# A change to a kernel

A Trainium2 kernel in raw Bass. Each change is traced through the code before it is run; then its result is given, and at the end why.

## The inputs

From the reference program:

~~~python
D_MODEL = 1024
BATCH = 1
SEQ = 512
DEPTH = 1
N_HEADS = 8
HEAD_DIM = 64
ATTN_WIDTH = N_HEADS * HEAD_DIM
KV_RANK = 128
IDX_HEADS = 8
IDX_DIM = 64
TOPK_MAX = 256
Q_BLOCK = 128
CHUNK = 128
GMLP_GROUPS = 4
GMLP_GROUP_DIM = 128
GMLP_WIDTH = GMLP_GROUPS * GMLP_GROUP_DIM
NUM_BUCKETS = 32
MAX_DISTANCE = 128
N_GROUPS = 4
EXPERTS_PER_GROUP = 8
N_EXPERTS = N_GROUPS * EXPERTS_PER_GROUP
TOP_K_INNER = 2
D_FF_EXPERT = 256
EPS = 1e-6
IN_SIZES = (ATTN_WIDTH, KV_RANK, IDX_HEADS * IDX_DIM, IDX_DIM, IDX_HEADS, GMLP_WIDTH, GMLP_WIDTH, D_MODEL, D_MODEL)
IN_COLS = ATTN_WIDTH + KV_RANK + IDX_HEADS * IDX_DIM + IDX_DIM + IDX_HEADS + 2 * GMLP_WIDTH + 2 * D_MODEL
DEPTH_2 = 2
N_HEADS_2 = 16
ATTN_WIDTH_2 = N_HEADS_2 * HEAD_DIM
DILATED_PATTERNS = ((128, 1), (512, 4), (2048, 16))
N_GROUPS_2 = len(DILATED_PATTERNS)
FOX_Q_BLOCK = 128
ROT_DIM = HEAD_DIM // 4
ROPE_THETA = 500000.0
D_FF = -(-8 * D_MODEL // (3 * 256)) * 256
RMS_EPS = 1e-6
NEG_INF = -1e30
def setup_inputs(seed=0):
    out = dict(first_inputs(seed))
    for name, value in second_inputs(seed + 1).items():
        if name != "x":
            out[name + "_2"] = value
    return out
def setup_inputs(seed=0):
    import zlib
    import numpy as np
    out = dict(_drawn_inputs(seed))
    spreads = {}
    factors = {'kv_norm_g': 4.367,
     'ln_v_g': 8.0,
     'ln_v_b': 5.228,
     'b_spatial': 8.0,
     'norm1_g': 3.17,
     'router_expert_b': 2.69,
     'final_norm_g': 4.301,
     'a_norm_2': 8.0,
     'b_norm_2': 6.675,
     'final_norm_2': 7.146,
     'ffn_norm_2': 5.805}
    for name, (base, spread) in spreads.items():
        noise = np.random.default_rng([zlib.crc32(name.encode()), seed]).standard_normal(out[name].shape)
        drawn = base * np.exp(spread * noise) if base else spread * noise
        out[name] = __import__('jax').numpy.asarray(drawn.astype(out[name].dtype))
    for name, factor in factors.items():
        out[name] = (out[name] * factor).astype(out[name].dtype)
    return out
~~~

## The kernel

This version passes the check below. Parts that the changes do not touch are left out, as marked.

~~~python
import concourse.bass as bass
from concourse import mybir
from contextlib import ExitStack
F32 = mybir.dt.float32
F32R = mybir.dt.float32r
I32 = mybir.dt.int32
ALU = mybir.AluOpType
ACT = mybir.ActivationFunctionType
AXX = mybir.AxisListType.X
P = 128
T = 512
NT = T // P
D = 1024
KD = D // P
HALF = 512
HH = 8
DH = 64
NE = 32
# ... lines 19 to 29 left out
R = 64
SLOTS = 50
TRIPS = SLOTS // 2 - 1
OOB = 4096
C_IDENT = 0
# ... lines 35 to 42 left out
C_SLOT = 1544
C_COS = C_SLOT + R
C_SIN = C_COS + 128
C_COLS = C_SIN + 128
# ... lines 47 to 49 left out
B_DIL = 25
B_AOUT = 61
B_FFN = [65, 83]
B_FOX = 67
# ... lines 54 to 58 left out
FF_ORDER = []
# ... lines 60 to 80 left out
def two_blocks_kernel(nc, a):
    ctx = ExitStack()
    def at(name, kb, shape, dt=F32):
        return nc.alloc_sbuf_tensor_at(name, shape, dt, offset=int((kb + 16) * 1024))
    X = at("X", 1, [P, NT, D])
    cst = at("cst", 17, [P, C_COLS])
    cursor = [33 * 1024 + 4 * C_COLS]
    def small(name, shape, dt=F32):
        size = 4
        for n in shape[1:]:
            size *= n
        t = nc.alloc_sbuf_tensor_at(name, shape, dt, offset=cursor[0])
        cursor[0] += -(-size // 32) * 32
        return t
# ... lines 95 to 99 left out
    eps_col = small("eps_col", [P, 1])
# ... lines 101 to 103 left out
    ss = small("ss", [P, NT])
# ... lines 105 to 108 left out
    gate_w = small("gate_w", [P, 2, NT])
    slot_rows = small("slot_rows", [R, SLOTS], I32)
    slot_expert = small("slot_expert", [1, SLOTS], I32)
    trips = small("trips", [1, 4], I32)
    rt_bias = small("rt_bias", [P, 36])
    gather_rows = small("gather_rows", [R, 2], I32)
    scatter_rows = small("scatter_rows", [R, 2], I32)
    w_idx = small("w_idx", [P, NT, HH])
    kvg = small("kvg", [P, 1])
    nmx = small("nmx", [P, 32])
    rsum = small("rsum", [P, 32])
    rinv = small("rinv", [P, 32])
# ... lines 121 to 126 stand in the diff
    top = small("top", [P, HH])
    mw = small("mw", [P, 3, HH])
    ms_w = small("ms_w", [P, 3, HH])
    mtot = small("mtot", [P, HH])
    assert cursor[0] <= 45 * 1024
    raw = at("raw", 29, [P, 2, 2048])
    w_high = at("w_high", 45, [P, 2, 2048], F32R)
    w_low = at("w_low", 61, [P, 2, 2048], F32R)
    h_high = at("h_high", 77, [P, KD, T], F32R)
    h_low = at("h_low", 93, [P, KD, T], F32R)
    AR = 109
# ... lines 138 to 172 left out
    g_wide = at("g_wide", AR + 72, [P, D])
    rt_raw = at("rt_raw", AR + 76, [P, KD, 36])
    rt_g = at("rt_g", AR + 77.25, [P, KD, 36])
    x_turn = at("x_turn", 93, [P, KD, T])
# ... lines 177 to 189 stand in the diff
    more_wide = at("more_wide", 98.25, [NE, P])
    logit = at("logit", AR + 24, [P, NT, 36])
    r1 = at("r1", AR + 24.75, [P, NT, NE])
    r2 = at("r2", AR + 24.75, [P, 2 * NT, NE])
    pick = at("pick", AR + 25.75, [P, 2, NT, NE])
    both = at("both", AR + 26.75, [P, NT, NE], F32R)
# ... lines 196 to 198 left out
    slotf = at("slotf", AR + 29.75, [1, SLOTS - NE, NE])
# ... lines 200 to 210 left out
    xg = at("xg", 29, [R, 2, D])
# ... lines 212 to 214 left out
    sg = at("sg", AR + 85, [R, FE])
    he = at("he", AR + 86, [R, FE])
    het = at("het", AR + 87, [P, 2, R])
# ... lines 218 to 223 stand in the diff
    dkT = at("dkT", AR + 24, [P, 4, T])
    o_st = at("o_st", AR + 32, [P, NT, HALF])
    dV = at("dV", AR + 64, [P, 2, NT, HALF])
# ... lines 227 to 243 left out
    part = at("part", AR + 91, [P, 2, 3, T // 2])
# ... lines 245 to 263 left out
    d_y = nc.dram_tensor("d_y", [2 * T, D], F32, kind="Internal").ap()
# ... lines 265 to 267 left out
    bank = [ctx.enter_context(nc.psum_tensor(f"bank{i}", [P, 512], F32)) for i in range(8)]
    G = bank[0:4]
    TB = bank[4:6]
    SB = bank[6:8]
# ... lines 272 to 274 left out
    ident = cst[:, C_IDENT:C_IDENT + P]
    ones = cst[:, C_ONES:C_ONES + P]
    def sem(name):
        return ctx.enter_context(nc.semaphore(name))
# ... lines 279 to 291 left out
    high_done = sem("high_done")
    low_done = sem("low_done")
    block_used = sem("block_used")
    phase_done = sem("phase_done")
# ... lines 296 to 343 left out
    rows_stored = sem("rows_stored")
# ... lines 345 to 366 left out
    m_scat0 = sem("m_scat0")
    m_scat1 = sem("m_scat1")
    m_turned = sem("m_turned")
    m_xt = sem("m_xt")
    m_het = sem("m_het")
# ... lines 372 to 374 left out
    m_he_turned = sem("m_he_turned")
    m_down = sem("m_down")
    m_y = sem("m_y")
# ... lines 378 to 383 stand in the diff
    dl_evac = sem("dl_evac")
    dl_rot = sem("dl_rot")
    dl_stored0 = sem("dl_stored0")
# ... lines 387 to 459 left out
    TURNS_AFTER = {9: (0, 2), 10: (1, 2), 11: (1, 2)}
    LAST_TURNS_AFTER = {9: (0, 3), 10: (2, 3)}
# ... lines 462 to 472 left out
    AO_FILL += [("last", 0, 0), ("tile", 1), ("last", 1, 0), ("last", 0, 1), ("tile", 2), ("last", 1, 1),
                ("last", 0, 2), ("tile", 3), ("last", 1, 2), ("last", 0, 3), ("last", 1, 3)]
# ... lines 475 to 485 left out
    def ring_place(l, e):
        s = (e + 4 * (B_FFN[l] % 2)) % 8
        cols = slice(512 * (s % 4), 512 * (s % 4) + 512)
# ... lines 489 to 521 left out
    Y_COLS = [slice(0, 256), slice(256, 512), slice(512, D)]
# ... lines 523 to 527 left out
    def _(sp):
        def load(n, slot, pieces):
            if not isinstance(n, int) or n >= 2:
                sp.wait_ge(low_done, n - 1)
# ... lines 532 to 544 left out
        for t in range(NT):
            sp.dma_start(X[:, t, :], a["x"][0, t * P:(t + 1) * P, :]).then_inc(part_loaded[t], 16)
        sp.dma_start(cst[:, 0:P], a["table"][:, 0:P]).then_inc(ident_loaded, 16)
# ... lines 548 to 550 left out
        sp.dma_start(cst[:, P:C_COLS], a["table"][:, P:C_COLS]).then_inc(cst_loaded, 16)
# ... lines 552 to 575 left out
        with sp.Fori(0, 4) as i:
            for c in range(2):
                n = B_GATES + 2 * i + c
                slot = (B_GATES + c) % 2
                dst = shaped(raw, slot, 8)
                src = by_k(w_in)
# ... lines 582 to 589 stand in the diff
            for i in range(2):
                load_wide(B_WOUT + 2 * half + i, a["w_out"][0], 4 * i, 512 * half)
            if half == 0:
                sp.wait_ge(pj_out, 12)
                sp.dma_start(X[:, :, :], a["x"][0].rearrange("(t p) d -> p t d", p=P)).then_inc(x_again, 16)
        def expert(w, e, inner):
            return a[w][0, bass.ds(e, 1), :, :].rearrange("o (p k) n -> p (o k) n", p=P) if inner == KD else \
# ... lines 597 to 619 left out
        for t in range(NT):
            sp.wait_ge(nm_rows, NT + t + 1)
            for k in range(2):
                sp.dma_start(d_rows[k * T + t * P:k * T + (t + 1) * P, :], xn[:, t, :]).then_inc(rows_stored, 16)
# ... lines 624 to 636 left out
        def next_down(j, b):
            e = slot_of(j)
            sp.wait_ge(m_down, j - 1)
            down(w_ring[b], e, m_dn[b])
        sp.wait_ge(rt_tables, 1)
        n_less = sp.value_load(trips[0:1, 1:2], min_val=NE // 2 - 1, max_val=TRIPS - 1)
        n_less2 = sp.value_load(trips[0:1, 2:3], min_val=NE // 2 - 2, max_val=TRIPS - 2)
        next_up(3, 1)
        next_up(4, 0)
        sp.wait_ge(m_down, 1)
        sp.dma_start(gw1[:, :], a["final_norm_g"].partition_broadcast(P)).then_inc(gains_loaded, 16)
        with sp.Fori(2, n_less) as i:
            next_down(2 * i - 1, 1)
            next_up(2 * i + 1, 1)
            next_down(2 * i, 0)
            next_up(2 * i + 2, 0)
        next_down(2 * n_less2 + 1, 1)
# ... lines 654 to 662 stand in the diff
                sp.dma_start(y_in[:, k, :, cols], d_y[k * T:(k + 1) * T, cols].rearrange("(t p) n -> p t n", p=P))\
                  .then_inc(landed, 16)
        def dil_block(v, kind, kh):
            load_wide(B_DIL + (v * 3 + kind) * 2 + kh, a["a_w_in_2"][0], 4 * kh,
                      3 * D * group_of(v) + kind * D + HALF * (v // 3))
# ... lines 668 to 685 left out
        for v in range(6):
            for kind in range(3):
                for kh in range(2):
                    if v or kind:
                        dil_block(v, kind, kh)
                    if v == 0 and kind == 2 and kh == 0:
                        sp.wait_ge(dl_out, NT)
                        sp.dma_start(X[:, :, :], xn[:, :, :]).then_inc(x_again, 16)
# ... lines 694 to 705 left out
        def ffn_loads(l):
# ... lines 707 to 713 left out
            for u, (kind, p) in enumerate(FF_LOADS):
                if u == 0:
                    sp.wait_ge(phase_done, 3 * (10 if l == 0 else 13))
                elif u < 3:
                    sp.wait_ge(low_done, n0 + u)
# ... lines 719 to 729 left out
                if l == 0 and u == 6:
                    sp.wait_ge(dl_rot, 12)
                    sp.dma_start(fw_raw[:, :, :], by_k(w_b)[:, :, 3 * D:3 * D + 16]).then_inc(fo_loaded, 16)
# ... lines 733 to 768 left out
    def _(pe):
        def phase_mark():
            pe.drain().then_inc(phase_done, 1)
        def phase_end(k):
            phase_mark()
            pe.wait_ge(phase_done, 3 * k)
# ... lines 775 to 790 left out
        def block_ready(n):
            pe.wait_ge(low_done, n + 1)
        def keep_clock(n, place=SB[1], cols=512):
            for _ in range(n):
                pe.matmul(place[:, 0:cols], ident, cst[:, 0:cols], start=True, stop=True)
# ... lines 796 to 804 left out
        def first_turns(rows, ready, clock=True):
            for m in range(chunk[0], chunk[0] + 2):
                if m >= 2:
                    pe.wait_ge(turn_free, m - 1)
            for tiles in (range(NT - 1), range(NT - 1, NT)):
                ready(tiles[-1] + 1)
                for c in range(2):
                    for t in tiles:
                        last = pe.transpose(TB[(chunk[0] + c) % 2][:, t * P:(t + 1) * P],
                                            rows[:, t, c * P:(c + 1) * P], ident)
                    if t == NT - 1:
                        last.then_inc(turned, 1)
                if clock:
                    keep_clock(1, cols=256 if len(tiles) > 1 else 512)
            chunk[0] += 2
# ... lines 820 to 866 left out
        def tall(n, j0, before=None):
# ... lines 868 to 916 left out
        def index_scores(unit):
# ... lines 918 to 921 left out
            out, cols, k = SB[unit % 2], slice(qt * P, (qt + 1) * P), (qt + 1) * P
# ... lines 923 to 970 left out
        def attend(base, tile0, q_, k_, v_, sc_, pt_, mask, steps, each, heads=HH, turns=0):
            deep = 2
            units = NT * heads
            def scores(u):
# ... lines 975 to 981 left out
                for i in range(2):
                    cols, adds = mask(qt, h + i)
# ... lines 984 to 1120 left out
        def turn_rows(j, b):
            for k in range(KD):
                last = pe.transpose(TB[b][:, k * R:(k + 1) * R], xg[:, b, k * P:(k + 1) * P], ident[0:R, 0:R])
            last.then_inc(m_turned, 1)
# ... lines 1125 to 1144 left out
        def down(j, b, uses, come=None):
            pe.wait_ge(m_het, j + 1)
# ... lines 1147 to 1152 left out
            pe.wait_ge(m_y, j + 1)
# ... lines 1154 to 1159 left out
            last.then_inc(m_down, 1)
        n_trips = pe.value_load(trips[0:1, 0:1], min_val=NE // 2, max_val=TRIPS)
# ... lines 1162 to 1169 left out
        with pe.Fori(1, n_trips) as i:
            turn_rows(2 * i + 1, 1)
            up(2 * i, 0, 2 * i - 1)
            down(2 * i - 1, 1, i, lambda: rows_come(0, i + 2))
# ... lines 1174 to 1186 stand in the diff
            kind, q = divmod(i, 4)
            pair, kh = slot_parts(v, q)
            n = B_DIL + (v * 3 + kind) * 2 + kh
# ... lines 1190 to 1212 left out
        def project_values(v, first, between=None):
            j = 0
            for i in range(first, 11 if v == 5 else 12):
                half, whole = (LAST_TURNS_AFTER if v == 5 else TURNS_AFTER).get(i, (0, 0))
# ... lines 1217 to 1241 left out
        def out_step(f, k):
# ... lines 1243 to 1261 left out
                wh, wl = weights((B_AOUT + k0 // 2 + half) % 2, 4)
                last = pass3(out[:, :], [tokens(x, k0 + k, t, 0) for x in hh], (wh[:, k, :], wl[:, k, :]),
                             k == 0, k == 3)
# ... lines 1265 to 1271 stand in the diff
            if c in (2, 4):
# ... lines 1273 to 1278 stand in the diff
        last.then_inc(few_out, 1)
        for i in range(4, 8):
            project(0, i)
# ... lines 1282 to 1371 left out
        def swiglu(l):
# ... lines 1373 to 1433 left out
            def down(s):
                pairs = FF_ORDER[s][1]
# ... lines 1436 to 1560 left out
        for step in rest[len(rest) // 2:]:
# ... lines 1562 to 1572 left out
    def _(act):
# ... lines 1574 to 1584 left out
        halves = [0]
# ... lines 1586 to 1610 left out
        def turned_norm(g, n):
            for c in range(KD):
                turned_high(h_high[:, c, :], gcol[:, g, c:c + 1])
                if 1 <= c <= 4:
                    if c == 1:
                        act.wait_ge(raw_loaded[n % 2], 32 * (n // 2 + 1))
                    cols = slice(512 * (c - 1), 512 * c)
# ... lines 1618 to 1626 left out
        for c in range(KD):
            if c < 4:
                cols = slice(512 * c, 512 * c + 512)
# ... lines 1630 to 1716 left out
        def take_gate(i):
            act.wait_ge(in_out, 28 + i + 1)
            act.activation(gates[:, 8 + i, :], G[2 + i % 2][:, :], ACT.Copy).then_inc(in_evac, 1)
        def gate_blocks(i):
            if i % 2:
                ahead(B_GATES + 4 + i // 2)
            if 2 <= i < 6:
                act.wait_ge(gm_mul, i - 1)
                act.activation(u_high[:, i - 2, :], uT[:, i - 2, :], ACT.Copy).then_inc(gm_high, 1)
# ... lines 1726 to 1732 left out
        def merged(c):
            act.wait_ge(pj_sum, c + 1)
            act.activation(merged_high[c // 4][:, c % 4, :], gates[:, c, :], ACT.Copy).then_inc(pj_high, 1)
# ... lines 1736 to 1783 left out
        def turned_he(j):
            act.wait_ge(m_he_turned, j + 1)
            act.activation(het[:, :, :], SB[0][:, 0:2 * R].rearrange("p (c n) -> p c n", c=2), ACT.Copy)\
               .then_inc(m_het, 1)
        def up_part(ring, b, q):
            act.activation(up_high[:, b, :, FE * q:FE * q + FE], ring[:, q, :].rearrange("p (k n) -> p k n", k=KD),
                           ACT.Copy).then_inc(m_high, 1)
# ... lines 1791 to 1795 left out
        def rows_high(j, b):
            act.wait_ge(m_turned, j + 1)
# ... lines 1798 to 1801 left out
        def gate(j, b):
# ... lines 1803 to 1805 left out
            act.activation(lower[:, :], G[b][R:2 * R, :], ACT.Copy).then_inc(m_lower, 1)
# ... lines 1807 to 1816 left out
        n_less = act.value_load(trips[0:1, 1:2], min_val=NE // 2 - 1, max_val=TRIPS - 1)
        n_less2 = act.value_load(trips[0:1, 2:3], min_val=NE // 2 - 2, max_val=TRIPS - 2)
# ... lines 1819 to 1826 left out
        with act.Fori(1, n_less) as i:
            period(2 * i, 0, i + 1)
            period(2 * i + 1, 1, i + 1)
        period(2 * n_less2 + 2, 0, n_less2 + 2)
        gate(2 * n_less2 + 2, 0)
        turned_he(2 * n_less2 + 2)
# ... lines 1833 to 1838 stand in the diff
        first_after = {2: (0, 1), 3: (2,), 4: (3,)}
        second_after = {4: (0,), 5: (1, 2), 7: (3,)}
        for c in range(KD):
            turned_high(h_high[:, c, :], gg[:, c:c + 1])
            for t in first_after.get(c, ()):
                norm_tile(2 * NT + t, t, y_summed, 2 * NT + t + 1)
# ... lines 1845 to 1868 left out
        def after_group(f):
            what = AO_FILL[f]
            if what[0] == "chunk":
                act.wait_ge(ao_out, f + 1)
                act.activation(h_high[:, what[1], :], G[2 + f % 2][:, :], ACT.Copy).then_inc(ao_high, 1)
            elif what[0] == "tile":
                act.wait_ge(ao_out, f + 1)
                act.activation(h_high[:, 4:8, what[1] * P:what[1] * P + P],
                               G[2 + f % 2][:, :].rearrange("p (k n) -> p k n", k=4), ACT.Copy).then_inc(ao_high, 1)
# ... lines 1878 to 1885 left out
        for v in range(6):
# ... lines 1887 to 1892 left out
            def copy(u):
                act.wait_ge(at_turned, unit0 + u + 1)
                act.activation(dPT[:, u % 3, :], TB[u % 2][:, :], ACT.Copy).then_inc(at_copied, 1)
# ... lines 1896 to 1946 left out
            norm_tile(NT * 4 + t, t, ao_free, AO_FILL.index(("last", 1, t)) + 1)
# ... lines 1948 to 1951 left out
        def wide_norm(g):
            for c in range(KD):
# ... lines 1954 to 1957 left out
                act.activation(wide, WB[c % 3][:, :], ACT.Copy, scale=gcol[:, g, c:c + 1]).then_inc(ff_wide, 1)
                act.wait_ge(ff_wide, ff_wides[0] + c + 1)
                act.activation(h_high[:, c, :], wide, ACT.Copy).then_inc(turn_high, 1)
            ff_wides[0] += KD + 4
        def swiglu(l):
# ... lines 1963 to 2070 left out
            def next_quarter(q):
                n, cols = B_FOX, slice(512 * q, 512 * q + 512)
# ... lines 2073 to 2134 left out
    def _(dve):
# ... lines 2136 to 2141 left out
        def step(ins):
            steps[0] += 1
            ins.then_inc(dve_step, 1)
            dve.wait_ge(dve_step, steps[0])
        def mul(out, x, y):
            return dve.tensor_tensor(out=out, in0=x, in1=y, op=ALU.mult)
        def add(out, x, y):
            return dve.tensor_tensor(out=out, in0=x, in1=y, op=ALU.add)
        def sub(out, x, y):
            return dve.tensor_tensor(out=out, in0=x, in1=y, op=ALU.subtract)
# ... lines 2152 to 2327 left out
        def beside(i):
            if i < 2 * TOPK // 8:
                pick_eight(2 + i // (TOPK // 8), i % (TOPK // 8))
            else:
                g = i - 2 * TOPK // 8
                dve.wait_ge(gm_high, g + 1)
                sub(u_low[:, g, :], uT[:, g, :], u_high[:, g, :].bitcast(F32)).then_inc(g_done, 1)
# ... lines 2335 to 2379 left out
        def up_part(ring, b, q):
            dve.tensor_tensor(out=up_low[:, b, :, FE * q:FE * q + FE],
                              in0=ring[:, q, :].rearrange("p (k n) -> p k n", k=KD),
                              in1=up_high[:, b, :, FE * q:FE * q + FE].bitcast(F32),
                              op=ALU.subtract).then_inc(m_low, 1)
# ... lines 2385 to 2395 left out
        def reduce(out, x, op):
            return dve.tensor_reduce(out=out, in_=x, axis=AXX, op=op)
# ... lines 2398 to 2410 left out
        step(dve.scalar_tensor_tensor(out=el2[:, :, :], in0=oh[:, 0, :, :], scalar=NEG, in1=el[:, :, :],
                                      op0=ALU.mult, op1=ALU.add))
# ... lines 2413 to 2423 left out
        step(dve.scalar_tensor_tensor(out=more[:, :], in0=SB[1][0:NE, 0:steps_of], scalar=1.0 / R,
                                      in1=cst[0:NE, C_SLOT + 1:C_SLOT + T // R], op0=ALU.mult, op1=ALU.is_gt))
# ... lines 2426 to 2429 left out
        pairs = pick[:, :, :, :].rearrange("p k t e -> p (k t) e")
        def by_pair(x):
            return x[:, :].unsqueeze(2)
# ... lines 2433 to 2437 left out
        sub(row(5), row(4), row(3)).then_inc(exp_in, 1)
        dve.wait_ge(rt_counted, 2)
        step(mul(r2[:, :, :].rearrange("p (k t) e -> p k (t e)", k=2),
                 pick[:, :, :, :].rearrange("p k t e -> p k (t e)"),
                 SB[0][:, 0:NT * NE].unsqueeze(1).broadcast_to([P, 2, NT * NE])))
        step(reduce(posf[:, :], r2[:, :, :], ALU.add))
        step(dve.scalar_tensor_tensor(out=cut7[:, :, :], in0=by_pair(posf).broadcast_to([P, 2 * NT, steps_of]),
                                      scalar=1.0 / R,
# ... lines 2446 to 2456 stand in the diff
        ends = G[0][:, 0:NE]
        step(dve.scalar_tensor_tensor(out=starts[:, :], in0=G[0][:, NE:2 * NE], scalar=float(NE - 1), in1=slots,
                                      op0=ALU.add, op1=ALU.subtract))
# ... lines 2460 to 2485 stand in the diff
        def rows(j, b):
            dve.wait_ge(m_xt_high, j + 1)
            sub(xt[:, b, :, R:2 * R], TB[b][:, :].rearrange("p (k n) -> p k n", k=KD),
                xt[:, b, :, 0:R].bitcast(F32)).then_inc(m_xt, 1)
        def inner(j, b):
            dve.wait_ge(m_lower, j + 1)
            for q in range(2):
                half = slice(FE * q, FE * q + FE)
                add(gated[:, half], lower[:, half], G[b][0:R, half]).then_inc(m_gated, 1)
            dve.wait_ge(m_silu, j + 1)
            dve.wait_ge(m_gated, 2 * j + 2)
            mul(he[:, :], sg[:, :], gated[:, FE:2 * FE]).then_inc(m_he, 1)
# ... lines 2498 to 2500 left out
        def out(j, b, i):
            dve.wait_ge(m_down, j + 1)
            if not isinstance(i, int) or i:
                dve.wait_ge(m_scat[b], 16 * i)
            dve.tensor_copy(y_out[:, b, 0:512], G[2][0:R, :])
            dve.tensor_copy(y_out[:, b, 512:1024], G[3][R:2 * R, :]).then_inc(m_y, 1)
# ... lines 2507 to 2513 left out
        dve.drain().then_inc(m_y, 1)
# ... lines 2515 to 2522 left out
        n_trips = dve.value_load(trips[0:1, 0:1], min_val=NE // 2, max_val=TRIPS)
        n_less = dve.value_load(trips[0:1, 1:2], min_val=NE // 2 - 1, max_val=TRIPS - 1)
        n_less2 = dve.value_load(trips[0:1, 2:3], min_val=NE // 2 - 2, max_val=TRIPS - 2)
# ... lines 2526 to 2530 left out
        step(mul(gate_w[:, 0, :], row(7), row(2)))
        step(mul(gate_w[:, 1, :], gate_w[:, 0, :], row(5)))
        period(2, 0, 0)
        period(3, 1, 0)
        with dve.Fori(2, n_less) as i:
            period(2 * i, 0, i - 1)
            period(2 * i + 1, 1, i - 1)
# ... lines 2538 to 2567 stand in the diff
            dve.wait_ge(nm_root, 2 * NT + t + 1)
            step(dve.reciprocal(rstd[:, t:t + 1], rms[:, t:t + 1]))
# ... lines 2570 to 2592 stand in the diff
        dil_low(4)
        first_rows(1)
        first_rows(2)
# ... lines 2596 to 2622 left out
        def after_group(f):
            what, g_ = AO_FILL[f], G[2 + f % 2]
            if what[0] == "chunk":
                dve.wait_ge(ao_high, what[1] + 1)
                sub(h_low[:, what[1], :], g_[:, :], h_high[:, what[1], :].bitcast(F32)).then_inc(ao_free, 1)
            elif what[0] == "tile":
                dve.wait_ge(ao_high, 4 + what[1] + 1)
                part = (slice(0, P), slice(4, 8), slice(what[1] * P, what[1] * P + P))
# ... lines 2631 to 2644 left out
        for t in range(NT):
            dve.tensor_copy(r12[P // NT * t:P // NT * (t + 1), 1, :], TB[0][0:P // NT, t:NT * NT:NT]).then_inc(r_moved, 1)
# ... lines 2647 to 2651 left out
        for v in range(6):
# ... lines 2653 to 2661 left out
            def merge_in(t):
# ... lines 2663 to 2667 left out
                sub(mw[:, :, :], msm[:, 0, :, c], top[:, :].unsqueeze(1).broadcast_to([P, 3, HH])).then_inc(exp_in, 1)
            def merge_scale(t):
# ... lines 2670 to 2682 left out
                mul(heads_of(b_), heads_of(b_), mw[:, 2, :].unsqueeze(2).broadcast_to([P, HH, DH])).then_inc(mg_scaled, 1)
                dve.wait_ge(mg_scaled, 2 * (NT * hf + t) + 1)
                add(a_, a_, b_).then_inc(mg_scaled, 1)
            def tile_end(t):
                if g == 0:
# ... lines 2688 to 2692 left out
                    mul(heads_of(b_), heads_of(G[t % 2][:, :]),
                        mw[:, 0, :].unsqueeze(2).broadcast_to([P, HH, DH])).then_inc(at_done, 1)
# ... lines 2695 to 2701 left out
            for u in range(units):
# ... lines 2703 to 2711 left out
                dve.scalar_tensor_tensor(out=view, in0=SB[u % 2][:, :].rearrange("p (e w) -> p e w", e=hu),
                                         scalar=SCALE, in1=cst[:, m0:m0 + w].unsqueeze(1).broadcast_to([P, hu, w]),
                                         op0=ALU.mult, op1=ALU.add).then_inc(at_read, 1)
                dve.wait_ge(at_read, unit0 - 32 + u + 1)
                c0 = HH * t + first_head(u % per_tile, hu)
                cols = slice(c0, c0 + 2 * hu - 1, 2)
# ... lines 2718 to 2749 left out
        def wide_norm(l):
            n = B_FFN[l]
            dve.wait_ge(high_done, n + 1)
            for q in range(4):
                cols = slice(512 * q, 512 * q + 512)
# ... lines 2755 to 2758 left out
            for c in range(KD):
# ... lines 2760 to 2764 left out
                if c % 2 == 0:
                    cols = slice(256 * c, 256 * c + 512)
# ... lines 2767 to 2782 left out
        def swiglu(l):
# ... lines 2784 to 2838 left out
            for s, (kind, x) in enumerate(FF_ORDER):
                first = FF_FIRST[s]
                if kind == "down":
# ... lines 2842 to 2846 left out
                    def onto_x(half, t):
# ... lines 2848 to 2854 left out
                        cols = X[:, t, HALF * half:HALF * half + HALF]
                        add(cols, SB[g % 2][:, :], cols).then_inc(st_free, 1)
                    for half in range(2):
# ... lines 2858 to 2871 left out
                        if l == 0 and x == (4, 5) and half:
                            dve.wait_ge(fo_high, 1)
                            sub(fw_split[:, :, 16:32], fw_raw[:, :, :], fw_split[:, :, 0:16].bitcast(F32)).then_inc(table_made, 1)
# ... lines 2875 to 2882 left out
                for j, m in enumerate(UNIT_STEPS):
# ... lines 2884 to 2888 left out
                    elif m == 2:
# ... lines 2890 to 2893 left out
                        add(d11, part[:, w % 2, 0, :], c_).then_inc(st_block, 1)
                    elif m == 5:
                        dve.wait_ge(st_used, e0 + e + 1)
                        dve.wait_ge(st_copied, copies + 2)
                        add(d22, part[:, w % 2, 1, :], a_).then_inc(st_block, 1)
                    elif m == 4:
                        dve.wait_ge(st_used, e0 + e + 1)
                        dve.wait_ge(st_copied, copies + 3)
                        add(d21, part[:, w % 2, 2, :], b_).then_inc(st_block, 1)
# ... lines 2903 to 2917 left out
        dve.scalar_tensor_tensor(out=fm[:, :, :], in0=fz[:, :, :], scalar=-1.0, in1=fz[:, :, :],
                                 op0=ALU.mult, op1=ALU.min).then_inc(exp_in, 1)
        dve.wait_ge(fo_l, 2)
        dve.scalar_tensor_tensor(out=fz[:, :, :], in0=fz[:, :, :], scalar=0.0, in1=fe[:, :, :],
                                 op0=ALU.min, op1=ALU.subtract).then_inc(table_made, 1)
        dve.wait_ge(few_out, 2)
        dve.tensor_copy(cT[:, :], SB[1][0:16, :]).then_inc(fo_row, 1)
# ... lines 2925 to 2956 left out
    def _(pool):
        def split_low(n, slot):
            pool.wait_ge(high_done, n + 1)
            for q in range(4):
                cols = slice(512 * q, 512 * q + 512)
                last = pool.tensor_tensor(out=w_low[:, slot, cols], in0=raw[:, slot, cols],
                                          in1=w_high[:, slot, cols].bitcast(F32), op=ALU.subtract)
            last.then_inc(low_done, 1)
# ... lines 2965 to 2974 left out
        def low_quarter(q, slot):
            cols = slice(512 * q, 512 * q + 512)
            pool.tensor_tensor(out=w_low[:, slot, cols], in0=raw[:, slot, cols], in1=w_high[:, slot, cols].bitcast(F32),
                               op=ALU.subtract).then_inc(q_low if q < 3 else low_done, 1)
        for q in range(4):
            pool.wait_ge(q_high if q < 3 else high_done, q + 1 if q < 3 else 1)
# ... lines 2981 to 2988 left out
        pool.dma_start(ids[:, :], a["pairs"]).then_inc(vec_loaded, 16)
        split_low(5, 1)
        split_pairs(6, 9)
        split_low(B_DIL - 1, (B_DIL - 1) % 2)
        pool.wait_ge(low_done, B_DIL)
        pool.memset(xg[:, :, :], 0.0).then_inc(m_idx, 6)
# ... lines 2995 to 3001 stand in the diff
            pool.wait_ge(m_idx, 6)
            pool.indirect_dma_start(out=xg[:, b, :], out_offset=None, in_=d_rows,
                                    in_offset=bass.IndirectOffsetOnAxis(ap=slot_rows[:, j:j + 1], axis=0),
                                    bounds_check=2 * T - 1 + j, oob_is_err=False).then_inc(m_gath[b], 16)
        def gather(j, b, copies):
            pool.tensor_copy(gather_rows[:, b:b + 1], column(j)).then_inc(m_idx, 1)
            pool.wait_ge(m_idx, copies)
            pool.indirect_dma_start(out=xg[:, b, :], out_offset=None, in_=d_rows,
                                    in_offset=bass.IndirectOffsetOnAxis(ap=gather_rows[:, b:b + 1], axis=0),
                                    bounds_check=2 * T - 1 + j, oob_is_err=False).then_inc(m_gath[b], 16)
        def scatter(j, b, copies, come=None):
            pool.tensor_copy(scatter_rows[:, b:b + 1], column(j)).then_inc(m_idx, 1)
            pool.wait_ge(m_idx, copies)
            if come is not None:
                pool.wait_ge(m_y, come)
            pool.indirect_dma_start(out=d_y, out_offset=bass.IndirectOffsetOnAxis(ap=scatter_rows[:, b:b + 1], axis=0),
                                    in_=y_out[:, b, :], in_offset=None,
                                    bounds_check=2 * T - 1 + j, oob_is_err=False).then_inc(m_scat[b], 16)
        def step(j, b):
            pool.wait_ge(m_turned, j + 1)
            gather(j + 2, b, 2 * j + 1)
            pool.wait_ge(m_y, j - 1)
            scatter(j - 3, 1 - b, 2 * j + 2)
# ... lines 3025 to 3027 left out
        n_trips = pool.value_load(trips[0:1, 0:1], min_val=NE // 2, max_val=TRIPS)
        n_less2 = pool.value_load(trips[0:1, 2:3], min_val=NE // 2 - 2, max_val=TRIPS - 2)
        for j in range(3):
            pool.wait_ge(m_turned, j + 1)
            first_gather(j + 2, j % 2)
        step(3, 1)
# ... lines 3034 to 3044 stand in the diff
            n, g, hf = B_DIL + 8 + 6 * v, group_of(v), v // 3
            def store(t):
# ... lines 3047 to 3083 left out
        for q in range(4):
            pool.wait_ge(q_high if q < 3 else high_done, 3 + q + 1 if q < 3 else B_FOX + 1)
# ... lines 3086 to 3094 left out
def _tables():
# ... lines 3096 to 3099 left out
    tab = np.zeros((P, C_COLS), f)
# ... lines 3101 to 3113 left out
    for order in range(2):
        for tile in range(NT):
            pos = np.arange(P) + P * tile if order == 0 else tile + NT * np.arange(P)
            ang = pos.astype(f)[:, None] * freq[None, :]
            for kind in range(2):
                c = 64 * order + 8 * (NT * kind + tile)
                tab[:, C_COS + c:C_COS + c + 8] = np.cos(ang)
                tab[:, C_SIN + c:C_SIN + c + 8] = np.sin(ang)
    n = np.maximum(T - 1 - np.arange(BAND), 0)
    large = 16 + (np.log(np.maximum(n, 1).astype(f) / 16) / f(np.log(128 / 16)) * 16).astype(np.int32)
# ... lines 3124 to 3130 stand in the diff
    from concourse.bass_utils import run_bass_kernel_spmd
    nc = bacc.Bacc("TRN2", target_bir_lowering=False, num_devices=1)
    arrays, a = {}, {}
    for name, value in [(n, inputs[n]) for n in _INPUTS] + list(_tables().items()):
        value = np.ascontiguousarray(value)
# ... lines 3136 to 3142 left out
~~~

## The check

Each version is built for the chip and then run in the instruction-level simulator with its race detector on. The run must end, and the outputs must be finite and agree with the reference within bounds. A version can fail by a data race, a semaphore race, a deadlock, NaN or inf, wrong values, a read of memory that it has not written, or a refusal by the build. The simulator fills memory that was never written with NaN and refuses most reads of bytes that still belong to an earlier tile.

## Change 1, to the kernel above

~~~diff
--- before.py
+++ after.py
@@ -121,6 +121,10 @@
     ln_mean = small("ln_mean", [P, NT])
     ln_sum = small("ln_sum", [P, NT])
     max8 = small("max8", [P, 8])
+    row_keep = small("row_keep", [P, 2 * NT])
+    slot_keep = small("slot_keep", [P, 2 * NT])
+    last_code = small("last_code", [P, 1])
+    code = small("code", [P, 2 * NT])
     dms = small("dms", [P, 2, 2, 32])
     msm = small("msm", [P, 2, 3, 32])
     m12 = small("m12", [P, 32])
@@ -177,13 +181,12 @@
     row_hot = at("row_hot", 93, [P, 2 * NT, R])
     slot_hot = at("slot_hot", 95, [P, 2 * NT, SLOTS])
     cut7 = at("cut7", 97, [P, 2 * NT, T // R - 1])
-    slote = at("slote", 97.25, [1, SLOTS])
-    cnt = at("cnt", 97.5, [1, 1])
+    slote = at("slote", 97.25, [P, SLOTS])
+    cnt = at("cnt", 97.5, [P, 1])
     over = at("over", 97.625, [P, 2 * NT])
     own = at("own", 97.6875, [P, 2 * NT])
     cut = at("cut", 97.75, [P, 2 * NT])
     posf = at("posf", 97.8125, [P, 2 * NT])
-    row_of = at("row_of", 97.875, [P, 2 * NT])
     starts = at("starts", 98, [P, NE])
     more = at("more", 98.125, [NE, T // R - 1])
     more_sum = at("more_sum", 98.1875, [NE, 1])
@@ -218,6 +221,10 @@
     y_out = at("y_out", AR + 88, [R, 2, D])
     y_in = at("y_in", AR, [P, 2, NT, D])
     gw1 = at("gw1", AR + 32, [P, D])
+    place = at("place", AR + 36, [P, 2, NT, 2 * R])
+    last_place = at("last_place", AR + 40, [2 * R, T])
+    last_rows = at("last_rows", AR + 44, [2 * R, D])
+    count = at("count", AR + 48, [P, 2 * R])
     gw2 = at("gw2", AR + 64, [P, D])
     qk = at("qk", AR, [P, 8, HALF])
     dqT = at("dqT", AR + 16, [P, 4, T])
@@ -378,6 +385,8 @@
     m_idx = sem("m_idx")
     y_summed = sem("y_summed")
     xg_free = sem("xg_free")
+    last_out = sem("last_out")
+    last_sum = sem("last_sum")
     r_moved = sem("r_moved")
     row_moved = sem("row_moved")
     dl_out = sem("dl_out")
@@ -582,8 +591,14 @@
                 load(n, slot, [(dst[:, 4 * k:4 * k + 4, :],
                                 src[:, 4 * k:4 * k + 4, bass.ds(2248 + 256 * c + 512 * i, 256)])
                                for k in range(2)])
+        def clear_rows(i):
+            sp.dma_start(d_y[i * P:(i + 1) * P, :], a["zeros"][:, :]).then_inc(rows_stored, 16)
         load_wide(B_PROJ, a["w_proj_b"][0], 0, 0)
+        for i in range(4):
+            clear_rows(i)
         load_wide(B_PROJ + 1, a["w_proj_a"][0], 0, 0)
+        for i in range(4, 8):
+            clear_rows(i)
         load_wide(B_PROJ + 2, a["w_proj_b"][0], 0, 512)
         load_wide(B_PROJ + 3, a["w_proj_a"][0], 0, 512)
         for half in range(2):
@@ -654,9 +669,9 @@
         next_up(2 * n_less2 + 3, 1)
         next_down(2 * n_less2 + 2, 0)
         next_down(2 * n_less2 + 3, 1)
-        sp.wait_ge(xg_free, 1)
+        sp.wait_ge(xg_free, 2)
         load_wide(B_DIL + 1, a["a_w_in_2"][0], 4, 3 * D * GROUP_ORDER[0])
-        sp.wait_ge(phase_done, 3 * 6)
+        sp.wait_ge(xg_free, 3)
         for piece, cols in enumerate(Y_COLS):
             for k in range(2):
                 landed = part_loaded[k if piece == 0 else piece + 1]
@@ -1174,13 +1189,26 @@
             turn_rows(2 * i + 2, 0)
             up(2 * i + 1, 1, 2 * i)
             down(2 * i, 0, i, lambda: rows_come(1, i + 2))
+        pe.wait_ge(last_out, 1)
+        for t in range(NT):
+            last = pe.transpose(TB[0][:, t * P:(t + 1) * P], place[:, 0, t, :], ident)
+        last.then_inc(last_sum, 1)
         pe.wait_ge(m_he, 2 * n_trips)
         pe.matmul(SB[1][0:R, 0:R], ident[:, 0:R], ident[:, 0:R], start=True, stop=True)
         turn_he()
         down(2 * n_trips - 1, 1, n_trips)
         phase_mark()
-        keep_clock(11)
-        pe.wait_ge(y_summed, 1)
+        def last_part(t, out, cols):
+            pe.matmul(out, last_place[:, t * P:(t + 1) * P], last_rows[:, cols], start=True, stop=True)\
+              .then_inc(last_sum, 1)
+        def last_halves(cols):
+            for t in range(NT):
+                last_part(t, SB[t // 2][:, 256 * (t % 2):256 * (t % 2) + 256], cols)
+        pe.wait_ge(m_het, 2 * n_trips + 1)
+        pe.wait_ge(last_out, 4)
+        last_halves(slice(0, 256))
+        pe.wait_ge(last_out, 5)
+        keep_clock(2, G[3])
         phase_mark()
         phase_mark()
         def project(v, i, between=None):
@@ -1265,7 +1293,8 @@
             if k == AO_LENGTH[f] - 1:
                 last.then_inc(ao_out, 1)
         first = chunk[0]
-        first_turns(X, lambda n: pe.wait_ge(y_summed, n))
+        first_turns(X, lambda n: pe.wait_ge(y_summed, n), False)
+        last_halves(slice(256, 512))
         for c in range(2, KD + 2):
             pe.wait_ge(turn_free, first + c - 1)
             first_four(c - 2)
@@ -1273,6 +1302,11 @@
                 pe.wait_ge(y_summed, 2 * NT if c == 2 else 3 * NT)
             if c < KD:
                 turn([X[:, t, c * P:(c + 1) * P] for t in range(NT)])
+            if c in (2, 3):
+                if c == 3:
+                    pe.wait_ge(y_summed, 2 * NT + 2)
+                for t in (2 * c - 4, 2 * c - 3):
+                    last_part(t, SB[t % 2][:, :], slice(512, D))
         pe.wait_ge(nm_rows, 4 * NT)
         for i in range(NT):
             last = pe.matmul(TB[0][0:P // NT, NT * i:NT * i + NT], ident[:, i:P:NT], r12[:, 0, :], start=True, stop=True)
@@ -1833,6 +1867,14 @@
         gate(2 * n_less2 + 3, 1)
         split_high(B_DIL, B_DIL % 2, B_DIL // 2 + 1)
         turned_he(2 * n_less2 + 3)
+        act.wait_ge(last_sum, 1)
+        act.activation(last_place[:, :], TB[0][:, :], ACT.Copy).then_inc(m_het, 1)
+        act.wait_ge(m_scat0, 16 * n_less)
+        act.activation(ss[:, 0:1], eps_col[:, :], ACT.Copy)
+        act.wait_ge(m_scat1, 16 * n_less)
+        act.activation(ss[:, 1:2], eps_col[:, :], ACT.Copy)
+        act.wait_ge(m_down, 2 * n_less2 + 3)
+        act.activation(ss[:, 2:3], eps_col[:, :], ACT.Copy).then_inc(xg_free, 1)
         root_table()
         phase_mark()
         split_high(B_DIL + 1, (B_DIL + 1) % 2, (B_DIL + 1) // 2 + 1)
@@ -2446,11 +2488,11 @@
                                       in1=cst[:, C_SLOT + 1:C_SLOT + T // R].unsqueeze(1)
                                       .broadcast_to([P, 2 * NT, steps_of]), op0=ALU.mult, op1=ALU.is_ge))
         step(reduce(cut[:, :], cut7[:, :, :], ALU.add))
-        step(dve.scalar_tensor_tensor(out=row_of[:, :], in0=cut[:, :], scalar=float(-R), in1=posf[:, :],
+        step(dve.scalar_tensor_tensor(out=row_keep[:, :], in0=cut[:, :], scalar=float(-R), in1=posf[:, :],
                                       op0=ALU.mult, op1=ALU.add))
         step(dve.tensor_tensor(out=row_hot[:, :, :],
                                in0=cst[:, C_SLOT:C_SLOT + R].unsqueeze(1).broadcast_to([P, 2 * NT, R]),
-                               in1=by_pair(row_of).broadcast_to([P, 2 * NT, R]), op=ALU.is_equal))
+                               in1=by_pair(row_keep).broadcast_to([P, 2 * NT, R]), op=ALU.is_equal))
         mul(row_hot[:, :, :], row_hot[:, :, :], by_pair(id_less).broadcast_to([P, 2 * NT, R]))
         step(add(own[:, :], own[:, :], cut[:, :]))
         dve.wait_ge(rt_counted, 3)
@@ -2460,26 +2502,30 @@
         places(over, starts[:, :])
         step(dve.scalar_tensor_tensor(out=over[:, :], in0=cut[:, :], scalar=1.0, in1=over[:, :],
                                       op0=ALU.min, op1=ALU.mult))
-        step(add(posf[:, :], own[:, :], over[:, :]))
+        step(add(slot_keep[:, :], own[:, :], over[:, :]))
         dve.tensor_tensor(out=slot_hot[:, :, :],
                           in0=cst[:, C_SLOT:C_SLOT + SLOTS].unsqueeze(1).broadcast_to([P, 2 * NT, SLOTS]),
-                          in1=by_pair(posf).broadcast_to([P, 2 * NT, SLOTS]),
+                          in1=by_pair(slot_keep).broadcast_to([P, 2 * NT, SLOTS]),
                           op=ALU.is_equal).then_inc(rt_ready, 1)
         step(dve.tensor_tensor(out=slotf[:, :, :], in0=ends[0:1, :].unsqueeze(1).broadcast_to([1, SLOTS - NE, NE]),
                                in1=cst[0:1, C_SLOT:C_SLOT + SLOTS - NE].unsqueeze(2).broadcast_to([1, SLOTS - NE, NE]),
                                op=ALU.is_le))
         dve.wait_ge(rt_counted, 4)
         dve.tensor_scalar(slot_rows[:, :], SB[0][0:R, 0:SLOTS], float(OOB), None, ALU.add).then_inc(rt_slots, 1)
-        dve.tensor_copy(slote[:, 0:NE], cst[0:1, C_SLOT:C_SLOT + NE])
-        step(reduce(slote[:, NE:SLOTS], slotf[:, :, :], ALU.add))
-        step(dve.tensor_scalar(slot_expert[:, :], slote[:, :], float(NE - 1), None, ALU.min))
-        step(dve.tensor_scalar(cnt[0:1, 0:1], ends[0:1, NE - 1:NE], float(NE), None, ALU.add))
-        step(dve.tensor_scalar(slote[:, 0:TRIPS], cst[0:1, C_SLOT:C_SLOT + 2 * TRIPS:2], cnt[0:1, 0:1], None,
+        dve.tensor_copy(slote[0:1, 0:NE], cst[0:1, C_SLOT:C_SLOT + NE])
+        step(reduce(slote[0:1, NE:SLOTS], slotf[:, :, :], ALU.add))
+        step(dve.tensor_scalar(slot_expert[:, :], slote[0:1, :], float(NE - 1), None, ALU.min))
+        step(dve.tensor_scalar(cnt[:, 0:1], ends[:, NE - 1:NE], float(NE), None, ALU.add))
+        step(dve.tensor_scalar(slote[:, 0:TRIPS], cst[:, C_SLOT:C_SLOT + 2 * TRIPS:2], cnt[:, 0:1], None,
                                ALU.is_lt))
-        step(reduce(posf[0:1, 0:1], slote[:, 0:TRIPS], ALU.add))
-        step(dve.tensor_scalar(posf[0:1, 1:2], posf[0:1, 0:1], -1.0, None, ALU.add))
+        step(reduce(posf[:, 0:1], slote[:, 0:TRIPS], ALU.add))
+        step(dve.tensor_scalar(posf[:, 1:2], posf[:, 0:1], -1.0, None, ALU.add))
         step(dve.tensor_scalar(posf[0:1, 2:3], posf[0:1, 0:1], -2.0, None, ALU.add))
         dve.tensor_copy(trips[:, 0:3], posf[0:1, 0:3]).then_inc(rt_tables, 1)
+        dve.tensor_scalar(last_code[:, 0:1], posf[:, 1:2], float(2 * R), None, ALU.mult)
+        step(dve.scalar_tensor_tensor(out=code[:, :], in0=slot_keep[:, :], scalar=float(R), in1=row_keep[:, :],
+                                      op0=ALU.mult, op1=ALU.add))
+        step(dve.tensor_scalar(code[:, :], code[:, :], last_code[:, 0:1], None, ALU.subtract))
         phase_mark()
         m_scat = [m_scat0, m_scat1]
         m_gath = [m_gath0, m_gath1]
@@ -2538,30 +2584,53 @@
         period(2 * n_less2 + 2, 0, n_less2)
         inner(2 * n_less2 + 2, 0)
         out(2 * n_less2 + 1, 1, n_less2)
-        inner(2 * n_less2 + 3, 1)
-        out(2 * n_less2 + 2, 0, n_less)
-        out(2 * n_less2 + 3, 1, n_less)
+        dve.tensor_copy(count[:, 0:R], cst[:, C_SLOT:C_SLOT + R])
+        step(dve.tensor_scalar(count[:, R:2 * R], cst[:, C_SLOT:C_SLOT + R], float(R), None, ALU.add))
+        for c in range(2 * NT):
+            k, t = divmod(c, NT)
+            last = dve.scalar_tensor_tensor(out=place[:, k, t, :], in0=count[:, :],
+                                            scalar=code[:, c:c + 1],
+                                            in1=gate_w[:, k, t:t + 1].broadcast_to([P, 2 * R]),
+                                            op0=ALU.is_equal, op1=ALU.mult)
+        step(last)
+        add(place[:, 0, :, :], place[:, 0, :, :], place[:, 1, :, :]).then_inc(last_out, 1)
+        dve.wait_ge(m_turned, 2 * n_trips + 1)
         for b in range(2):
             dve.wait_ge(m_gath[b], 16 * n_trips + 16)
-            last = dve.tensor_copy(xg[:, b, 0:1], G[2][0:R, 0:1])
-        last.then_inc(xg_free, 1)
+            last = dve.tensor_copy(xg[:, b, 0:1], cst[0:R, 0:1])
+        last.then_inc(xg_free, 2)
+        inner(2 * n_less2 + 3, 1)
+        def out_last(j, b):
+            dve.wait_ge(m_down, j + 1)
+            dve.tensor_copy(last_rows[R * b:R * b + R, 0:512], G[2][0:R, :]).then_inc(last_out, 1)
+            last = dve.tensor_copy(last_rows[R * b:R * b + R, 512:1024], G[3][R:2 * R, :])
+            last.then_inc(last_out, 1)
+            return last
+        out_last(2 * n_less2 + 2, 0)
+        dve.drain().then_inc(m_y, 1)
         dve.wait_ge(high_done, B_DIL + 1)
         sub(w_low[:, B_DIL % 2, :], raw[:, B_DIL % 2, :], w_high[:, B_DIL % 2, :].bitcast(F32)).then_inc(low_done, 1)
-        for b in range(2):
-            dve.wait_ge(m_scat[b], 16 * n_trips)
-            dve.tensor_copy(y_out[:, b, 0:1], G[2][0:R, 0:1])
+        out_last(2 * n_less2 + 3, 1)
         phase_mark()
         dve.wait_ge(gains_loaded, 32)
         mul(gg[:, :], gcol[:, NORM_A, :], gcol[:, 6, :])
-        n = B_DIL + 1
-        dve.wait_ge(high_done, n + 1)
-        sub(w_low[:, n % 2, :], raw[:, n % 2, :], w_high[:, n % 2, :].bitcast(F32)).then_inc(low_done, 1)
         def weighted(k, t, cols):
             return dve.scalar_tensor_tensor(out=X[:, t, cols], in0=y_in[:, k, t, cols], scalar=gate_w[:, k, t:t + 1],
                                             in1=X[:, t, cols], op0=ALU.mult, op1=ALU.add)
-        def pair_sum(t, cols):
-            step(weighted(0, t, cols))
-            weighted(1, t, cols).then_inc(y_summed, 1)
+        def pair_sums(tiles, cols):
+            for k in range(2):
+                for t in tiles:
+                    last = weighted(k, t, cols)
+                step(last)
+        def last_sums(tiles, cols, n, part):
+            for t in tiles:
+                dve.wait_ge(last_sum, n + t + 2)
+                x = X[:, t, cols]
+                add(x, part(t), x).then_inc(y_summed, 1)
+        def halves(t):
+            return SB[t // 2][:, 256 * (t % 2):256 * (t % 2) + 256]
+        def whole(t):
+            return SB[t % 2][:, :]
         def dil_low(c):
             turned_low(h_low[:, c, :], h_high[:, c, :], gg[:, c:c + 1])
         def first_rows(t):
@@ -2570,23 +2639,23 @@
             dve.scalar_tensor_tensor(out=xn[:, t, :], in0=X[:, t, :], scalar=rstd[:, t:t + 1], in1=gw1[:, :],
                                      op0=ALU.mult, op1=ALU.mult).then_inc(nm_rows, 1)
         dve.wait_ge(part_loaded[0], 32)
-        for t in range(NT):
-            last = weighted(0, t, Y_COLS[0])
-        step(last)
         dve.wait_ge(part_loaded[1], 32)
-        for t in range(NT):
-            weighted(1, t, Y_COLS[0]).then_inc(y_summed, 1)
+        pair_sums(range(NT), Y_COLS[0])
+        last_sums(range(NT), Y_COLS[0], 0, halves)
         dil_low(0)
         dil_low(1)
         dve.wait_ge(part_loaded[2], 48)
-        for t in range(NT):
-            pair_sum(t, Y_COLS[1])
+        pair_sums(range(NT), Y_COLS[1])
+        last_sums(range(NT), Y_COLS[1], NT, halves)
         dve.wait_ge(part_loaded[3], 48)
-        pair_sum(0, Y_COLS[2])
-        pair_sum(1, Y_COLS[2])
+        pair_sums(range(2), Y_COLS[2])
+        last_sums(range(2), Y_COLS[2], 2 * NT, whole)
         dil_low(2)
-        pair_sum(2, Y_COLS[2])
-        pair_sum(3, Y_COLS[2])
+        pair_sums(range(2, NT), Y_COLS[2])
+        last_sums(range(2, NT), Y_COLS[2], 2 * NT, whole)
+        n = B_DIL + 1
+        dve.wait_ge(high_done, n + 1)
+        sub(w_low[:, n % 2, :], raw[:, n % 2, :], w_high[:, n % 2, :].bitcast(F32)).then_inc(low_done, 1)
         dve.wait_ge(y_summed, 3 * NT)
         dil_low(3)
         first_rows(0)
@@ -2995,7 +3064,7 @@
         m_gath = [m_gath0, m_gath1]
         m_scat = [m_scat0, m_scat1]
         pool.wait_ge(rt_slots, 1)
-        pool.wait_ge(rows_stored, 32 * NT)
+        pool.wait_ge(rows_stored, 64 * NT)
         def column(j):
             return slot_rows[:, j:j + 1] if isinstance(j, int) else slot_rows[:, bass.ds(j, 1)]
         def first_gather(j, b):
@@ -3034,11 +3103,8 @@
         with pool.Fori(2, n_trips) as i:
             step(2 * i, 0)
             step(2 * i + 1, 1)
-        for j in range(2):
-            pool.wait_ge(m_y, 2 * n_less2 + 3 + j)
-            scatter(2 * n_less2 + 1 + j, 1 - j, 4 * n_trips + 1 + j)
-        pool.wait_ge(m_scat[1], 16 * n_less2 + 16)
-        scatter(2 * n_less2 + 3, 1, 4 * n_trips + 3, 2 * n_less2 + 5)
+        pool.wait_ge(m_y, 2 * n_less2 + 3)
+        scatter(2 * n_less2 + 1, 1, 4 * n_trips + 1)
         split_pairs(B_DIL + 2, 3)
         unit0 = 32
         for v in range(5):
@@ -3124,7 +3190,7 @@
     bucket = np.where(n < 16, n, np.minimum(large, 31))
     buckets = (np.arange(32)[:, None] == bucket[None, :]).astype(f)
     pairs = (np.arange(2 * T).reshape(2 * NT, P).T).astype(np.int32)
-    return {"table": tab, "buckets": buckets, "pairs": np.ascontiguousarray(pairs)}
+    return {"table": tab, "buckets": buckets, "pairs": np.ascontiguousarray(pairs), "zeros": np.zeros((P, D), f)}
 def kernel(**inputs):
     import numpy as np
     import concourse.bacc as bacc
~~~

### Trace

1. Hunks, in order.
- Four `small` tiles: `row_keep`, `slot_keep`, `last_code`, `code`.
- `slote` and `cnt` grow to 128 partitions; `row_of` goes.
- `place` AR+36..40, `last_place` AR+40..42, `last_rows` AR+44..48, `count` AR+48..48.5.
- Semaphores `last_out`, `last_sum`.
- SP: eight zero fills of `d_y` on `rows_stored`; the `y_in` gate moves from `phase_done` 18 to `xg_free` 3.
- PE: transposes of `place` into TB[0], `last_part` matmuls into SB[0] and SB[1], `keep_clock` into G[3], no clock in `first_turns`.
- ACT: copy to `last_place`, three carrier copies into `ss`, one `xg_free` increment.
- DVE: router codes, `place`, `out_last`, reordered sums.
- Pool: waits `64 * NT`; the last two scatters go.
- Host: `zeros`.

2. Space. The cursor starts at 33·1024 + 4·1864 = 41248 B, against 46080. The four new tiles take 32 B each, 128 B. Several `small` lines are left out, so the total cannot be formed. `slote` is 200 B at 97.25, below `cnt` at 97.5 and above `cut7` (224 B at 97). No clash there.

3. Clearing `d_y`. Eight fills of 128 rows cover 1024 = 2T rows. `rows_stored` gets 8·16 from them and 8·16 from the `d_rows` stores, 256 = `64 * NT`. Only the full count releases Pool, so every fill lands before a scatter. Rows of the last two slots then read as zero, which is finite.

4. Codes. With n trips, `posf[:, 1:2]` is n−1 and `last_code` is 128(n−1), which is 64(2n−2). `code` is 64·slot + row − 64(2n−2): 0..63 for slot 2n−2, 64..127 for slot 2n−1. `count` holds 0..127. Earlier slots are negative, so they match nothing. All are small exact integers. `ends` is widened to all partitions; its neighbour `G[0][:, NE:2 * NE]` was already read on all partitions, though the producing matmul is left out. `last_code` has no `step`, but the stepped `code` op lies between it and its reader on a FIFO engine.

5. Values. `place[token, row]` holds the gate weight; k=0 and k=1 are added, the tile is transposed, and the matmul contracts `last_place[row, token]` with `last_rows[row, cols]`. `out_last` writes G[2][0:R] and G[3][R:2R] into columns 0:512 and 512:1024 of `last_rows`, the same two halves that `out` put in `y_out`, on partitions 0..63 for slot 2n−2 and 64..127 for slot 2n−1. The sum equals what the scattered rows gave.

6. Does dropping two `out` calls starve `m_y`? After `out(2n-3)` it is 2n−1. `down(2n-1)` needs 2n, and `dve.drain().then_inc(m_y, 1)` after the first `out_last` supplies it, with the G reads finished. Pool's `m_y` wait 2n−1 releases scatter 2n−3, copies 4n+1, following 4n in `step(2n-1)`. Scatters 0..2n−3 are n−1 of each parity, so ACT's two waits of `16 * n_less` are met.

7. Can `xg_free` be met by the wrong increment? DVE adds 2, then runs `inner(2n-1)`. PE's last `turn_he` waits `m_he` 2n, and ACT waits for that in `turned_he` before its own increment. So the values are 2 and then 3, in that order. DVE's `m_turned` 2n+1 covers `turn_rows(2n)`, and each `m_gath` reaches 16(n+1). No semaphore race.

8. TB[0] and SB hand-over. The transposes wait for `last_out` 1, which follows DVE's earlier row reads. ACT copies TB[0] and raises `m_het` to 2n+1; PE waits exactly that before `last_halves`, which also covers ACT's last read of SB[0]. `last_out` is 1, then 2, 3, then 4, 5; cols 0:512 of both halves are ready at 4 and the rest at 5. `keep_clock(2, G[3])` waits 5, after DVE's G[3] reads.

9. Deadlock in the sums? `last_sum` is 1, then 2..5, 6..9, 10..13. DVE's waits `n + t + 2` are 2..5, 6..9, 10..13. The second `last_halves` follows `first_turns`, which waits `y_summed` 4. At c=2, PE has `y_summed` 8, then issues 10 and 11. DVE then reaches `y_summed` 10, which PE awaits at c=3 before issuing 12 and 13. `dil_low(2)` needs only the turn at c=2. The later `low_done` of B_DIL+1 still precedes `dil_low(3)`. It progresses.

10. Are the shared banks safe? `last_halves` puts t=0 and t=1 in SB[0], columns 0:256 and 256:512, and t=2 and t=3 in SB[1]. Each matmul increments `last_sum`. DVE's first `dve.wait_ge(last_sum, n + t + 2)` is 2, meaning only t=0 has finished. It then runs `add(x, part(t), x)` on SB[0] while PE may be writing t=1 into the same bank and all four quadrants. The Trainium skill's PSUM page says a TensorE write and a VectorE access to one bank and quadrant collide even at disjoint columns, and says to guard by bank.

11. Does something else order the two? DVE waits `gains_loaded` and `part_loaded`; SP's `y_in` loads hang on `xg_free` 3, which depends on `m_het`, scatters and `m_down` 2n−1, none of which follows the t=1 matmul. DVE's `phase_mark` drains DVE and increments; it waits for no other engine. The next wait, 3, comes after the t=0 add is issued. For t=2, wait 4 leaves t=3 free to write SB[1] likewise. In time, eight `weighted` operations stand in front, so an overlap is unlikely, but this is duration, not order. The second `last_halves` repeats it: `dil_low` depends on the first turns, not on `last_sum` 7. The third round uses whole banks and is clean.

12. Early writes. `y_in` now loads before `down(2n-1)` ends, and `w_low` of B_DIL is written before it. The placements of `w_ring`, `up_low` and `xt` are left out, so these stay undecided. The new AR+36..48.5 tiles have the same gap.

13. Weighing. Arithmetic, counts and progress all close. What stands is the pair access to one PSUM bank in `last_halves` and `last_sums`, unordered by any printed semaphore, with the hidden placements as a second possible race. Timing may keep the engines apart, and a detector that works by bytes would let disjoint columns go, so a pass stays quite possible. The forecast is a PSUM bank conflict.

Verdict before the run: it fails with a data race (chance of passing: 48 in 100).

### Result

The version failed with a data race.

~~~text
PsumBankConflict: PSUM bank conflict (core 0): DVE READ(bank6) and the earlier PE WRITE(bank6) both use PSUM bank 6, partitions 0-31, and nothing orders them: the earlier instruction is PE instruction #2813 and engine DVE is only synchronized with PE instructions through #2812.
Prior Instruction I-3257 :  PE Matmult out=[dt.float32@bank6_set+256:[[512, 128], [1, 256]]] in=[dt.float32@last_rows_183_set:[[1024, 128], [1, 256]], dt.float32@last_place_182_set+128:[[512, 128], [1, 128]]] start_tensor_calc=True stop_tensor_calc=True tile_size=(128, 128) tile_position=(0, 0)  update:S[last_sum]++1
Current Instruction I-18679 : DVE TensorTensor wait:S[last_sum]>=2 out=[dt.float32@X_49_set:[[4096, 128], [1, 256]]] in=[dt.float32@bank6_set:[[512, 128], [1, 256]], dt.float32@X_49_set:[[4096, 128], [1, 256]]] op=AluOpType.add  update:S[y_summed]++1
~~~

## Trying a fix

Steps 10 and 11 found it: DVE's wait for `last_sum` 2 covers PE through #2812 (t=0), while #2813 writes columns 256:512 of bank6. The repair must cover both writers of a bank in both halves rounds, so the shared wait counts the pair.

~~~diff
--- before.py
+++ after.py
@@ -2625,5 +2625,5 @@
         def last_sums(tiles, cols, n, part):
             for t in tiles:
-                dve.wait_ge(last_sum, n + t + 2)
+                dve.wait_ge(last_sum, n + t + 3 - t % 2)
                 x = X[:, t, cols]
                 add(x, part(t), x).then_inc(y_summed, 1)
~~~

The waits become 3, 3, 5, 5, then 7, 7, 9, 9, then 11, 11, 13, 13, so each bank's two half writes end before DVE reads it. Progress holds: 10 and 11 are issued together at c=2, and 12 and 13 need only `y_summed` 10. PE reuses the banks after `y_summed` 4, 8 and 10. The risk left is a fault hidden so far, such as a later write over `last_rows` or `last_place` by code left out. Chance of passing: 77 in 100.

The patched version passed the check.

The run confirms that the paired waits close the conflict in both halves rounds; the patched version was not run on a chip. The patch cures the fault and keeps the change whole. It also makes the `whole` round's t=0 and t=2 adds wait for a matmul in the other bank, which nothing needs. The forecast's "need only `y_summed` 10" is too narrow: `pe.wait_ge(turn_free, first + c - 1)` also stands before matmuls 12 and 13.

## Why change 1 failed

The deciding rule is in the Trainium skill's PSUM page: a TensorE write and a VectorE read in one bank and quadrant collide even at disjoint columns, so order is owed per bank and quadrant. Before the change these sums took both operands from SBUF, `y_in` and `X`, so no PSUM bank was shared here.

On a chip an overlap would raise the collision error and mostly return wrong data to the reader. Eight `weighted` operations before the add make the overlap depend on timing; not run.

The trace in hindsight. The forecast was right, and by the right cause. Step 10 decided it, and step 11 excluded another order; both hold. The second round that step 11 names had the same open wait, 6 for t=0, and the patched version waits 7 there.

Step 13's doubt, that a detector going by bytes would let disjoint columns go, is settled: the check reports the conflict by bank and partitions, although the columns are disjoint. Step 12 rested on left-out placements; the patched version leaves those loads and tiles as they were, so under this check they raise nothing.

To carry over. When several matmuls share one PSUM bank and each raises a semaphore, check that another engine's read of that bank is ordered, before or after, against every matmul that writes a quadrant it reads there, not only against the one whose columns it reads.
